# A change to a kernel

A Trainium2 kernel in Tile. Each change is traced through the code before it is run; then its result is given, and at the end why.

## The inputs

From the reference program:

~~~python
D_MODEL = 1024
BATCH = 1
SEQ = 1024
DEPTH = 1
HEAD_DIM = 64
N_Q_HEADS = 8
N_KV_HEADS = 2
Q_REP = N_Q_HEADS // N_KV_HEADS
ATTN_WIDTH = N_Q_HEADS * HEAD_DIM
KV_WIDTH = N_KV_HEADS * HEAD_DIM
WINDOW = 128
ATTN_BLOCK = 128
N_GMLP_GROUPS = 8
GMLP_WIDTH = D_MODEL - ATTN_WIDTH
GMLP_GROUP_DIM = GMLP_WIDTH // N_GMLP_GROUPS
CHUNK = 128
MIX_WIDTH = ATTN_WIDTH + GMLP_WIDTH
IN_WIDTH = ATTN_WIDTH + 2 * KV_WIDTH + 2 * GMLP_WIDTH
N_EXPERTS = 32
TOP_K = 4
D_FF = D_MODEL
SWIGLU_LIMIT = 7.0
SWIGLU_ALPHA = 1.702
MOE_BLOCK = 128
LN_EPS = 1e-5
DEEPNORM_ALPHA = (2.0 * DEPTH) ** 0.25
DEEPNORM_BETA = (8.0 * DEPTH) ** -0.25
NEG_INF = -1e30
kernel_name = "hybrid_swa_sink_gmlp_moe_deepnorm"
~~~

The reference program's inputs, by name, type and shape:

~~~text
x: float32 [1, 1024, 1024]
w_in: float32 [1, 1024, 1792]
b_in: float32 [1, 1792]
sinks: float32 [1, 8]
ln_v_g: float32 [1, 512]
ln_v_b: float32 [1, 512]
w_spatial: float32 [1, 8, 128, 128]
b_spatial: float32 [1, 8, 128]
w_out: float32 [1, 1024, 1024]
b_out: float32 [1, 1024]
ln1_g: float32 [1, 1024]
ln1_b: float32 [1, 1024]
w_router: float32 [1, 1024, 32]
b_router: float32 [1, 32]
w_gate: float32 [1, 32, 1024, 1024]
b_gate: float32 [1, 32, 1024]
w_up: float32 [1, 32, 1024, 1024]
b_up: float32 [1, 32, 1024]
w_down: float32 [1, 32, 1024, 1024]
b_down: float32 [1, 32, 1024]
ln2_g: float32 [1, 1024]
ln2_b: float32 [1, 1024]
~~~

## The kernel

This version passes the check below. Parts that the changes do not touch are left out, as marked.

~~~python
import math
from contextlib import ExitStack
import concourse.bass as bass
import concourse.tile as tile
from concourse import mybir
from concourse._compat import with_exitstack
F32 = mybir.dt.float32
F32R = mybir.dt.float32r
F16 = mybir.dt.float16
I32 = mybir.dt.int32
AF = mybir.ActivationFunctionType
OP = mybir.AluOpType
AX = mybir.AxisListType
PSUM = bass.MemoryType.PSUM
DRAM = bass.MemoryType.DRAM
S, D, NB = 1024, 1024, 8
ALPHA = 2.0 ** 0.25
EPS = 1e-5
NEG = -1e30
SENT = -3.0e38
BIG = 3.0e38
NE = 32
# ... lines 23 to 27 left out
XB, WB, RB, GB, LALD = 1, 3, 6, 4, (2, 4)
# ... lines 29 to 32 left out
class Layer:
    def __init__(self, tc, ctx, a):
        self.tc, self.nc, self.a = tc, tc.nc, a
        self.base = ctx.enter_context(tc.tile_pool(name="base", bufs=1))
        self.dram = ctx.enter_context(tc.tile_pool(name="dram", bufs=1, space=DRAM))
    def consts(self):
        nc, p, a = self.nc, self.base, self.a
        self.iden = p.tile([128, 128], F32, name="iden")
        ones = p.tile([128, 128], F32, name="ones")
        nc.gpsimd.memset(ones, 1.0)
        nc.gpsimd.affine_select(self.iden, ones, pattern=[[-1, 128]], compare_op=OP.is_equal, fill=0.0,
                                base=0, channel_multiplier=1)
        self.amask = p.tile([128, 2, 128], F32, name="amask")
        nc.gpsimd.memset(self.amask, 0.0)
        nc.gpsimd.affine_select(self.amask[:, 0], self.amask[:, 0], pattern=[[1, 128]], compare_op=OP.is_gt,
                                fill=NEG, base=0, channel_multiplier=-1)
        nc.gpsimd.affine_select(self.amask[:, 1], self.amask[:, 1], pattern=[[-1, 128]], compare_op=OP.is_ge,
                                fill=NEG, base=0, channel_multiplier=1)
# ... lines 51 to 54 left out
        self.mhalf = p.tile([128, 8], F32, name="mhalf")
# ... lines 56 to 61 left out
        nc.gpsimd.affine_select(self.below, self.ones16, pattern=[[1, 128]], compare_op=OP.is_gt, fill=0.0,
                                base=0, channel_multiplier=-1)
        self.iota1 = p.tile([128, 256], F16, name="iota1")
        nc.gpsimd.iota(self.iota1, pattern=[[1, 256]], base=1, channel_multiplier=0,
                       allow_small_or_imprecise_dtypes=True)
        self.dummy = p.tile([128, 2], F32, name="dummy")
        nc.gpsimd.iota(self.dummy[:, 0:1], pattern=[[1, 1]], base=S, channel_multiplier=1,
                       allow_small_or_imprecise_dtypes=True)
        nc.gpsimd.tensor_scalar(self.dummy[:, 1:2], self.dummy[:, 0:1], -1.0, None, op0=OP.mult)
        self.tri = p.tile([96, 32], F32, name="tri")
        self.ibd = p.tile([96, 96], F32, name="ibd")
        nc.sync.dma_start(self.ibd, a["slots"])
        for g in range(3):
            gs = slice(32 * g, 32 * g + 32)
            nc.gpsimd.affine_select(self.tri[gs], ones[gs, 0:32], pattern=[[-1, 32]], compare_op=OP.is_gt,
                                    fill=0.0, base=0, channel_multiplier=1)
        self.ecol = p.tile([32, 1], F16, name="ecol")
        nc.gpsimd.iota(self.ecol, pattern=[[1, 1]], base=0, channel_multiplier=1,
                       allow_small_or_imprecise_dtypes=True)
        self.LG = p.tile([128, NB, 36], F32, name="LG")
        nc.gpsimd.memset(self.LG, SENT)
        self.T8 = p.tile([128, NB, 8], F32, name="T8")
        nc.gpsimd.memset(self.T8, SENT)
        self.M = p.tile([128, NB, NE], F16, name="M")
        self.cum = p.tile([128, NB + 1, NE], F16, name="cum")
        nc.gpsimd.memset(self.cum[:, 0], 0.0)
        self.TS = p.tile([96, NB, 128], F16, name="TS")
        self.FH = p.tile([128, NB], F32, name="FH")
# ... lines 90 to 289 stand in the diff
            nc.vector.tensor_add(st[:, 4], st[:, 3], st[:, 2])
            nc.vector.reciprocal(st[:, 4], st[:, 4])
# ... lines 292 to 299 stand in the diff
                for z in range(2):
# ... lines 301 to 341 stand in the diff
            nc.vector.tensor_add(x[:, cs], PO.pop((b, n)), x[:, cs])
            if n == 0:
                HT[b] = pb.tile([128, 2, 6], F32, name="bn", bufs=2), pb.tile([128, 4], F32, name="mv", bufs=2)
            nc.vector.bn_stats(HT[b][0][:, n], x[:, cs])
            if n:
                self.scale1(*HT[b])
        def norm1(b):
            x = XB[b]
            st, mv = HT.pop(b)
            self.scale2(mv)
# ... lines 352 to 387 stand in the diff
            lg = self.LG[:, b, 0:NE]
            nc.vector.tensor_add(lg, p2[:, :32], brow)
            t8 = pb.tile([128, 8], F32, name="t8", bufs=2)
            nc.vector.max(t8, lg)
            gt = pb.tile([128, 44], F32, name="gt", bufs=1)
            nc.vector.tensor_scalar(gt[:, 32:33], t8[:, 0:1], -1.0, None, op0=OP.mult)
            nc.scalar.activation(gt[:, 0:32], lg, AF.Exp, bias=gt[:, 32:33])
            nc.scalar.activation(gt[:, 36:40], t8[:, 0:4], AF.Exp, bias=gt[:, 32:33], accum_out=gt[:, 33:34])
            nc.vector.tensor_copy(self.T8[:, b, 0:4], t8[:, 0:4])
            mr = pb.tile([128, 36], F32, name="mr", bufs=2)
            nc.vector.match_replace(out=mr, in_to_replace=self.T8[:, b], in_values=self.LG[:, b], imm_value=BIG)
            mk = self.M[:, b]
            nc.vector.tensor_scalar(mk, mr[:, 0:NE], 1.0e38, None, op0=OP.is_gt)
            nc.vector.tensor_add(self.cum[:, b + 1], self.cum[:, b], mk)
            TK[b] = gt
        def route4(b):
            gt, mk = TK.pop(b), self.M[:, b]
            p3 = ps.tile([128, 512], F32, name="psc", bufs=2)
            nc.tensor.matmul(p3[:, :32], self.below, mk, start=True, stop=False)
            nc.tensor.matmul(p3[:, :32], self.ones16, self.cum[:, b], start=False, stop=True)
            nc.vector.reciprocal(gt[:, 34:35], gt[:, 33:34])
            nc.vector.scalar_tensor_tensor(gt[:, 0:32], gt[:, 0:32], gt[:, 34:35], mk, op0=OP.mult, op1=OP.mult)
            sk = TK[b] = pb.tile([128, 96], F16, name="sk", bufs=2)
            nc.vector.tensor_copy(sk[:, 32:64], gt[:, 0:32])
            nc.vector.tensor_sub(gt[:, 0:32], gt[:, 0:32], sk[:, 32:64])
            nc.vector.tensor_scalar(sk[:, 64:96], gt[:, 0:32], G2S, None, op0=OP.mult)
            nc.vector.scalar_tensor_tensor(sk[:, 0:32], p3[:, :32], 1.0, mk, op0=OP.add, op1=OP.mult)
        def route5(b):
# ... lines 416 to 455 stand in the diff
        nc.gpsimd.memset(self.V[:, :, :, 1:2], 1.0)
        nc.gpsimd.iota(self.V[:, :, :, 0:1], pattern=[[128, NB], [0, NE], [0, 1]], base=0, channel_multiplier=1,
                       allow_small_or_imprecise_dtypes=True)
        self.PP = p.tile([128, NB, NE], F16, name="PP")
        w = p.tile([96, 8], F32, name="rkw")
        row = p.tile([128, NE], F32, name="crow")
        tot = p.tile([128, 3, NE], F16, name="tot")
        nc.vector.tensor_copy(tot, self.cum[:, NB:NB + 1].to_broadcast([128, 3, NE]))
        pr = ps.tile([128, 512], F32, name="pr", bufs=2)
        nc.tensor.matmul(pr[:, :NE], self.ones16, tot[:, 0], start=True, stop=True)
        nc.tensor.matmul(pr[:96, 64:65], tot.rearrange("p a e -> p (a e)"), self.ones16[:, 0:1], start=True, stop=True)
        nc.vector.tensor_copy(row, pr[:, :NE])
        nc.vector.tensor_copy(w[:, 0:1], pr[:96, 64:65])
        eq = p.tile([96, NE], F32, name="eq")
        nc.vector.scalar_tensor_tensor(eq, row[:96], w[:, 0:1], self.tri, op0=OP.is_equal, op1=OP.mult)
        nc.vector.scalar_tensor_tensor(eq, row[:96], w[:, 0:1], eq, op0=OP.is_gt, op1=OP.add,
                                       accum_out=w[:, 1:2])
        perm = p.tile([96, 96], F16, name="perm")
        nc.vector.tensor_scalar(perm, self.ibd, w[:, 1:2], None, op0=OP.is_equal)
        cnt = p.tile([32, 1], F16, name="cnt")
        nc.vector.tensor_copy(cnt, w[:32, 0:1])
        pe = ps.tile([128, 512], F32, name="pr", bufs=2)
# ... lines 478 to 488 left out
        for g in range(2):
            pv = ps.tile([128, 4, 128], F32, name="pv", bufs=2)
# ... lines 491 to 495 left out
    def moe(self):
        tc, nc, a, pm, ps = self.tc, self.nc, self.a, self.pw, self.psm
# ... lines 498 to 506 left out
        def rows_of(j):
            oh = OH.pop(j)
            pt = ps.tile([128, 512], F32, name="pt", bufs=2)
# ... lines 510 to 513 left out
        def index(j):
            for o, m in subs(j):
                t = pm.tile([128, 4], F32, name="ixf", bufs=4)
                nc.vector.tensor_copy(t[:m], PT.pop((j, o))[:m])
                ix = IDX[j, o] = pm.tile([128, 1], I32, name="ix", bufs=16)
                nc.vector.scalar_tensor_tensor(t[:m, 0:1], t[:m, 1:2], self.dummy[:m, 1:2], t[:m, 0:1],
                                               op0=OP.mult, op1=OP.add)
                nc.vector.tensor_scalar(ix[:m], t[:m, 0:1], self.dummy[:m, 0:1], None, op0=OP.add)
                gw = GW[j, o] = pm.tile([128, 1], F32, name="gw", bufs=16)
                nc.vector.scalar_tensor_tensor(gw[:m], t[:m, 3:4], 1.0 / G2S, t[:m, 2:3], op0=OP.mult, op1=OP.add)
# ... lines 524 to 528 left out
        XP = {}
        def xpose(j, o, m):
# ... lines 531 to 533 left out
            for z in range(2):
                pt = XP[j, o, z] = ps.tile([128, 8, 128], F16, name="pt", bufs=2)
# ... lines 536 to 541 left out
        pieces, at = [], {}
# ... lines 543 to 553 left out
        RAW, W, OH, PT, PG = {}, {}, {}, {}, {}
        nfl = [0]
        self.FL = self.pm.tile([128, NFL], F32, name="FL")
        def load(i):
            if not 0 <= i < len(pieces):
                return
            kind, j, hf = pieces[i]
# ... lines 561 to 568 left out
                w = RAW[i, z] = pm.tile([128, 4, 512], F32, name="raw", bufs=RB)
# ... lines 570 to 585 left out
        def bc(t, c0, nf, n):
            return t[:, c0:c0 + nf, None].to_broadcast([128, nf, n])
# ... lines 588 to 630 left out
        YP = {}
        def turn(j, o, m):
            for g in range(2):
                pt = YP[j, o, g] = ps.tile([128, 4, 128], F32, name="pt", bufs=2)
                for i in range(4):
                    nc.tensor.transpose(pt[:m, i], YT[j][:, 4 * g + i, o:o + m], self.iden)
# ... lines 637 to 698 left out
    def rescue(self):
        tc, nc, a, pm = self.tc, self.nc, self.a, self.pm
        with tc.tile_pool(name="psq", bufs=1, space=PSUM) as ps:
# ... lines 702 to 708 left out
            pt = ps.tile([128, 512], F32, name="pa", bufs=1)
# ... lines 710 to 719 left out
        with tc.If(some > 0):
            with tc.tile_pool(name="rq", bufs=1) as p, tc.tile_pool(name="psq2", bufs=1, space=PSUM) as ps:
# ... lines 722 to 742 left out
                with tc.For_i(0, NE, 1) as j:
# ... lines 744 to 747 left out
                    at = p.tile([128, 1], F32, name="at")
# ... lines 749 to 752 left out
                    nk = nc.values_load(nblk[0:1, bass.ds(j, 1)], min_val=0, max_val=NB)
# ... lines 754 to 756 left out
    def block(self, p, ps, vj, pj, at, e, bi):
# ... lines 758 to 760 left out
        nc.vector.tensor_scalar(at, at, 128.0, None, op0=OP.add)
# ... lines 762 to 764 left out
        pt = ps.tile([128, 512], F32, name="pa", bufs=1)
# ... lines 766 to 774 left out
        x = p.tile([128, D], F32, name="xr")
        nc.gpsimd.indirect_dma_start(out=x, out_offset=None, in_=self.h32,
                                     in_offset=bass.IndirectOffsetOnAxis(ap=ix, axis=0))
        def turn(src, name):
            dst = p.tile([128, NB, 128], F32, name=name)
            for g in range(2):
                pp = ps.tile([128, 4, 128], F32, name="pb", bufs=2)
                for i in range(4):
                    nc.tensor.transpose(pp[:, i], src(4 * g + i), self.iden)
                nc.vector.tensor_copy(dst[:, 4 * g:4 * g + 4], pp)
            return dst
        def product(kind, hf, rhs, name):
            w = p.tile([128, 8, 512], F32, name="w", bufs=2)
            nc.sync.dma_start(w, a["w_" + kind][bass.ds(e, 1), hf].rearrange("o p k c -> p (o k) c"))
            pp = ps.tile([128, 4, 128], F32, name=name, bufs=1)
# ... lines 790 to 793 left out
        def bc(c):
            return bi[:, c:c + 4, None].to_broadcast([128, 4, 128])
        xT = turn(lambda i: x[:, 128 * i:128 * i + 128], "xT")
        hid = p.tile([128, 8, 128], F32, name="hd")
        for hf in range(2):
            pg = product("g", hf, xT, "pg")
# ... lines 800 to 817 left out
    def final(self):
        nc, a, p = self.nc, self.a, self.pf
        x = [p.tile([128, D], F32, name=f"x{b}") for b in range(NB)]
        st = p.tile([128, NB, 2, 6], F32, name="bn")
# ... lines 822 to 830 left out
        def scale(b):
# ... lines 832 to 834 left out
            else:
                nc.vector.tensor_scalar(col(3, b), col(0, b), col(2, b), -1.0, op0=OP.mult, op1=OP.mult)
                nc.scalar.activation(x[b], x[b], AF.Identity, scale=col(2, b), bias=col(3, b))
        def mul(b):
            if b not in self.BY_DVE:
                nc.vector.tensor_mul(x[b], x[b], self.l2g)
        def add(b):
# ... lines 842 to 844 left out
        for b in range(NB):
            nc.sync.dma_start(x[b], self.acc[128 * b:128 * b + 128])
        for i in range(NB + 3):
            for f, d in ((stats, 0), (scale, 1), (mul, 2), (add, 3)):
                if 0 <= i - d < NB:
                    f(i - d)
    def scale1(self, st, mv):
        nc = self.nc
        nc.vector.bn_aggr(mv[:, 0:2], st)
        nc.vector.tensor_scalar(mv[:, 1:2], mv[:, 1:2], EPS, None, op0=OP.add)
        nc.gpsimd.tensor_tensor(mv[:, 2:3], mv[:, 1:2], self.mhalf[:, 0:1], op=OP.pow)
    def scale2(self, mv):
        self.nc.vector.tensor_scalar(mv[:, 3:4], mv[:, 0:1], mv[:, 2:3], -1.0, op0=OP.mult, op1=OP.mult)
    def run(self):
# ... lines 859 to 870 stand in the diff
                self.l2g = self.pm.tile([128, D], F32, name="l2g")
                self.l2b = self.pm.tile([128, D], F32, name="l2b")
                with tc.tile_pool(name="pw", bufs=1) as self.pw, tc.tile_pool(name="psm", bufs=1, space=PSUM) as self.psm:
                    self.moe()
                with tc.tile_pool(name="pf", bufs=1) as self.pf:
                    self.final()
                    self.rescue()
@with_exitstack
def hybrid_layer(ctx, tc, a):
    Layer(tc, ctx, a).run()
def lay(x, w_in, b_in, sinks, ln_v_g, ln_v_b, w_spatial, b_spatial, w_out, b_out, ln1_g, ln1_b, w_router, b_router, w_gate, b_gate,
        w_up, b_up, w_down, b_down, ln2_g, ln2_b):
    import numpy as np
    c = np.ascontiguousarray
# ... lines 885 to 899 stand in the diff
    d["bs_rep"] = c(np.repeat(b_spatial[0].reshape(4, 2, 128).transpose(1, 0, 2), 64, axis=0))
    rows = np.concatenate([qperm, np.arange(512, 1024)])
    d["w_o"] = c(w_out[0][rows].reshape(8, 128, 8, 128).transpose(2, 1, 0, 3))
    d["b_out"], d["ln1_g"], d["ln1_b"], d["b_router"] = c(b_out), c(ln1_g), c(ln1_b), c(b_router)
    d["w_r"] = c(w_router[0].reshape(8, 128, 32).transpose(1, 0, 2))
    for n, w in (("w_g", w_gate), ("w_u", w_up), ("w_d", w_down)):
        d[n] = c(w[0].reshape(NE, 8, 128, 2, 512).transpose(0, 3, 2, 1, 4))
    bias = np.stack([b_gate[0], b_up[0], b_down[0]], 1).reshape(NE, 24, 128)
    d["b_e"] = c(bias.transpose(0, 2, 1))
    slots = np.full((3, 32, 3, NE), -1.0, np.float32)
    for g in range(3):
        slots[g, :, g] = ORDER
    d["slots"] = slots.reshape(96, 96)
    d["ln2_g"], d["ln2_b"] = c(ln2_g), c(ln2_b)
    return d
def kernel(**inputs):
    import numpy as np
    import concourse.bacc as bacc
    from concourse.bass_utils import run_bass_kernel_spmd
    arrays = lay(**{k: np.asarray(v) for k, v in inputs.items()})
# ... lines 920 to 926 left out
~~~

## The check

Each version is built for the chip and then run in the instruction-level simulator with its race detector on. The run must end, and the outputs must be finite and agree with the reference within bounds. A version can fail by a data race, a semaphore race, a deadlock, NaN or inf, wrong values, a read of memory that it has not written, or a refusal by the build. The simulator fills memory that was never written with NaN and refuses most reads of bytes that still belong to an earlier tile. Tile gives a tile its slot at its first write; tiles of one tag take their slots in the order in which the code first writes them, while other ready work may be reordered; a deadlock over slots is found when the kernel is built.

## Change 1, to the kernel above

~~~diff
--- before.py
+++ after.py
@@ -90,200 +90,254 @@
         self.htab = self.dram.tile([S + 128, 2 * D], F16, name="htab")
         self.h32 = self.dram.tile([S + 128, D], F32, name="h32")
         self.acc = self.dram.tile([S + 128, D], F32, name="acc")
-    def load_consts_a(self):
-        nc, p, a = self.nc, self.keep, self.a
-        self.bT = p.tile([128, 9], F32, name="bT")
-        nc.gpsimd.dma_start(self.bT, a["b_t"])
-        self.sink = p.tile([128, 8], F32, name="sink")
-        nc.gpsimd.dma_start(self.sink, a["sink"].to_broadcast([128, 8]))
     def row(self, pool, name, n, eng=None):
         t = pool.tile([128, n], F32, name=name)
         (eng or self.nc.gpsimd).dma_start(t, self.a[name].to_broadcast([128, n]))
         return t
-    def phase_a(self):
+    def mixer(self):
         tc, nc, a = self.tc, self.nc, self.a
-        p = self.keep
-        pa = self.pa
-        ps = self.psa
-        self.q = p.tile([128, 4, S], F32, name="q")
-        self.kbd = p.tile([128, 2, S], F32, name="kbd")
-        self.v = p.tile([128, NB, 128], F32, name="v")
-        self.u = p.tile([128, 4, S], F32, name="u")
-        self.g = p.tile([128, NB, 512], F32, name="g")
+        keep = self.keep
+        self.q = keep.tile([128, 4, S], F32, name="q")
+        self.kbd = keep.tile([128, 2, S], F32, name="kbd")
+        self.v = keep.tile([128, NB, 128], F32, name="v")
+        self.u = keep.tile([128, 4, S], F32, name="u")
+        self.g = keep.tile([128, NB, 512], F32, name="g")
+        self.stages()
+        with ExitStack() as right:
+            def pool(n):
+                return right.enter_context(tc.tile_pool(name=n, bufs=1, side="right"))
+            self.px, self.pl, self.pwt = pool("px"), pool("pl"), pool("pwt")
+            raw = ExitStack()
+            self.prw = raw.enter_context(tc.tile_pool(name="prw", bufs=1, side="right"))
+            self.project(raw)
+        self.pb = self.left.enter_context(tc.tile_pool(name="pb", bufs=1))
+        self.blocks()
+    def project(self, raw):
+        tc, nc, a = self.tc, self.nc, self.a
+        px, pl, pwt, prw, ps = self.px, self.pl, self.pwt, self.prw, self.ps
         nc.gpsimd.memset(self.kbd[0:64, 1], 0.0)
         nc.gpsimd.memset(self.kbd[64:128, 0], 0.0)
-        zero = pa.tile([128, S], F32, name="zero")
+        ORD = ["q0", "q1", "q2", "q3", "k", "v", "g0", "g1", "u0", "u1", "u2", "u3"]
+        TCOL = {"q0": 0, "q1": 1, "q2": 2, "q3": 3, "k": 4, "v": 5, "u0": 6, "u1": 7, "u2": 8, "u3": 9}
+        seq = [(h, pc) for h in range(2) for pc in ORD]
+        RW, W, XR, xh, xl = {}, {}, {}, {}, {}
+        def load_w(i):
+            pc = seq[i][1]
+            if pc in TCOL:
+                t = prw.tile([128, 8, 128], F32, name="rw", bufs=5)
+                nc.sync.dma_start(t, a["w_t"][TCOL[pc]])
+                RW[i] = [t]
+            else:
+                RW[i] = []
+                for z in range(2):
+                    t = prw.tile([128, 4, 256], F32, name="rw", bufs=5)
+                    nc.sync.dma_start(t, a["w_m"][int(pc[1]), z])
+                    RW[i].append(t)
+        def split_w(i):
+            W[i] = []
+            for t in RW.pop(i):
+                s = list(t.shape)
+                wh = pwt.tile(s, F32R, name="wh", bufs=3)
+                wl = pwt.tile(s, F32R, name="wl", bufs=3)
+                m = s[1] // 2
+                for k in (slice(0, m), slice(m, 2 * m)):
+                    nc.scalar.activation(wh[:, k], t[:, k], AF.Copy)
+                    nc.vector.tensor_sub(wl[:, k], t[:, k], wh[:, k].bitcast(F32))
+                W[i].append((wh, wl))
+        def load_x(h, k):
+            t = XR[h, k] = prw.tile([128, 2, 512], F32, name="rw", bufs=5)
+            nc.sync.dma_start(t, a["x_t"][h, :, k:k + 2])
+        def split_x(h, k):
+            r = XR[h, k & ~1][:, k & 1]
+            t = xh[h, k] = px.tile([128, 512], F32R, name="xh", bufs=10)
+            nc.scalar.activation(t, r, AF.Copy)
+            l = xl[h, k] = px.tile([128, 512], F32R, name="xl", bufs=10)
+            nc.vector.tensor_sub(l, r, t.bitcast(F32))
+        def t_mm(i):
+            h = seq[i][0]
+            (wh, wl), = W.pop(i)
+            pt = ps.tile([128, 512], F32, name="psp", bufs=2)
+            for k in range(8):
+                nc.tensor.matmul(pt, wh[:, k], xh[h, k], start=(k == 0), stop=False)
+                nc.tensor.matmul(pt, wh[:, k], xl[h, k], start=False, stop=False)
+                nc.tensor.matmul(pt, wl[:, k], xh[h, k], start=False, stop=(k == 7))
+            return pt
+        def t_out(i, pt):
+            h, pc = seq[i]
+            c = TCOL[pc]
+            hs = slice(512 * h, 512 * h + 512)
+            if pc[0] == "q":
+                nc.scalar.activation(self.q[:, c, hs], pt, AF.Identity, bias=self.bT[:, c:c + 1])
+            elif pc == "k":
+                for z in range(2):
+                    zs = slice(64 * z, 64 * z + 64)
+                    nc.vector.tensor_scalar(self.kbd[zs, z, hs], pt[zs], self.bT[zs, c:c + 1], None, op0=OP.add)
+            elif pc == "v":
+                vt = pl.tile([128, 4, 128], F32, name="vt", bufs=1)
+                nc.scalar.activation(vt.rearrange("p a b -> p (a b)"), pt, AF.Identity, bias=self.bT[:, c:c + 1])
+                def back():
+                    pv = ps.tile([128, 4, 128], F32, name="pst", bufs=2)
+                    for t in range(4):
+                        nc.tensor.transpose(pv[:, t], vt[:, t], self.iden)
+                    nc.vector.tensor_copy(self.v[:, 4 * h:4 * h + 4], pv)
+                slots.setdefault(i + 1, []).append(back)
+            else:
+                nc.scalar.activation(self.u[:, c - 6, hs], pt, AF.Gelu_apprx_tanh, bias=self.bT[:, c:c + 1])
+        def m_block(i, t, w):
+            h, pc = seq[i]
+            b, n = 4 * h + t, int(pc[1])
+            pm = ps.tile([128, 512], F32, name="psp", bufs=2)
+            ts = slice(128 * t, 128 * t + 128)
+            for k in range(8):
+                wh, wl = w[k // 4]
+                nc.tensor.matmul(pm[:, :256], xh[h, k][:, ts], wh[:, k % 4], start=(k == 0), stop=False)
+                nc.tensor.matmul(pm[:, :256], xl[h, k][:, ts], wh[:, k % 4], start=False, stop=False)
+                nc.tensor.matmul(pm[:, :256], xh[h, k][:, ts], wl[:, k % 4], start=False, stop=(k == 7))
+            g = self.g[:, b, 256 * n:256 * n + 256]
+            nc.vector.tensor_add(g, pm[:, :256], self.bvg[:, 256 * n:256 * n + 256])
+            nc.scalar.activation(g, g, AF.Gelu_apprx_tanh)
+        LN = {}
+        def bc(x):
+            return x[:, :, None].to_broadcast([128, 8, 64])
+        def ln1(b):
+            g = self.g[:, b].rearrange("p (a d) -> p a d", d=64)
+            st = pl.tile([128, 4, 8], F32, name="lnst", bufs=4)
+            sq = pl.tile([128, 8, 64], F32, name="lnsq", bufs=2)
+            LN[b] = g, st, sq
+            nc.vector.tensor_reduce(st[:, 0], g, axis=AX.X, op=OP.add)
+            nc.vector.tensor_scalar(st[:, 1], st[:, 0], 1.0 / 64, None, op0=OP.mult)
+            nc.vector.tensor_sub(g, g, bc(st[:, 1]))
+            nc.scalar.activation(sq, g, AF.Square)
+        def ln2(b):
+            g, st, sq = LN[b]
+            nc.vector.tensor_reduce(st[:, 2], sq, axis=AX.X, op=OP.add)
+            nc.vector.tensor_scalar(st[:, 2], st[:, 2], 1.0 / 64, EPS, op0=OP.mult, op1=OP.add)
+            nc.gpsimd.tensor_tensor(st[:, 3], st[:, 2], self.mhalf, op=OP.pow)
+        def ln3(b):
+            g, st, sq = LN.pop(b)
+            nc.vector.tensor_mul(g, g, bc(st[:, 3]))
+            nc.gpsimd.tensor_mul(self.g[:, b], self.g[:, b], self.lvg)
+            nc.gpsimd.tensor_add(self.g[:, b], self.g[:, b], self.lvb)
+        slots = {}
+        def later(i, f, *x):
+            slots.setdefault(i, []).append(lambda: f(*x))
+        P = len(ORD)
+        for h in range(2):
+            i0 = P * h + ORD.index("g1") + 1
+            for j in range(2):
+                for b in (4 * h + 2 * j, 4 * h + 2 * j + 1):
+                    later(i0 + j, ln1, b)
+                    later(i0 + j + 1, ln2, b)
+                    later(i0 + j + 2, ln3, b)
+            slots[i0 + 1].sort(key=lambda f: 0)
+        for f, i in ((lambda: self.softmax(0), P + 1), (lambda: self.weigh(0), P + 2), (lambda: self.gate(0), P + 4),
+                     (lambda: self.turn(0), P + 3), (lambda: self.attend_mm(0), P + 5), (lambda: self.attend_ml(0), P + 5)):
+            slots.setdefault(i, []).append(f)
+        load_w(0)
+        for k in range(0, 8, 2):
+            load_x(0, k)
+        load_w(1)
+        self.small_loads(pl)
+        split_w(0)
+        for k in range(8):
+            split_x(0, k)
+        split_w(1)
+        load_w(2)
+        load_w(3)
+        n = len(seq)
+        self.t4 = None
+        for i, (h, pc) in enumerate(seq):
+            if i + 2 < n:
+                split_w(i + 2)
+            if i + 4 < n:
+                load_w(i + 4)
+            if i == P - 4:
+                for k in range(0, 4, 2):
+                    load_x(1, k)
+            if i == P - 2:
+                split_x(1, 0)
+                split_x(1, 1)
+            if i == P - 2:
+                for k in range(4, 8, 2):
+                    load_x(1, k)
+            if i == n - 2:
+                raw.close()
+                self.start_out()
+            if pc in TCOL:
+                pt = t_mm(i)
+                t_out(i, pt)
+            else:
+                w = W.pop(i)
+                for t in range(4):
+                    m_block(i, t, w)
+            if i == P - 1:
+                for k in range(2, 8):
+                    split_x(1, k)
+            for f in slots.pop(i, []):
+                f()
+        for i in sorted(slots):
+            for f in slots[i]:
+                f()
+    def small_loads(self, pl):
+        nc, a, p = self.nc, self.a, self.pk
+        self.bvg = self.row(pl, "b_g", 512)
+        self.lvg = self.row(pl, "ln_vg", 512)
+        self.lvb = self.row(pl, "ln_vb", 512)
+        zero = p.tile([128, 4, 2, 256], F32, name="s", bufs=1).rearrange("p a b c -> p (a b c)")[:, :D]
         nc.gpsimd.memset(zero, 0.0)
         nc.gpsimd.dma_start(self.htab[S:], zero.bitcast(F16))
         nc.gpsimd.dma_start(self.h32[S:], zero)
         nc.gpsimd.dma_start(self.acc[S:], zero)
-        xh, xl = {}, {}
-        def load_x(h):
-            xr = pa.tile([128, 8, 512], F32, name="raw", bufs=1)
-            for k in range(0, 8, 2):
-                nc.sync.dma_start(xr[:, k:k + 2], a["x_t"][h, :, k:k + 2])
-            return xr
-        def split_x(h, xr, k):
-            t = pa.tile([128, 512], F32R, name="xh", bufs=10)
-            nc.scalar.activation(t, xr[:, k], AF.Copy)
-            xh[h, k] = t
-            l = pa.tile([128, 512], F32R, name="xl", bufs=10)
-            nc.vector.tensor_sub(l, xr[:, k], t.bitcast(F32))
-            xl[h, k] = l
-        def load_w(pc):
-            kind, c0, n = pc
-            if kind == "T":
-                w = pa.tile([128, 8, 128 * n], F32, name="rw", bufs=2)
-                for i in range(n):
-                    nc.sync.dma_start(w[:, :, 128 * i:128 * i + 128], a["w_t"][c0 + i])
-            else:
-                w = pa.tile([128, 8, 320], F32, name="rw", bufs=2)
-                nc.sync.dma_start(w, a["w_m"][c0])
-            return w
-        def split_w(pc, w):
-            n = w.shape[2]
-            wh = pa.tile([128, 8, n], F32R, name="wh", bufs=2)
-            wl = pa.tile([128, 8, n], F32R, name="wl", bufs=2)
-            for k in range(0, 8, 4):
-                nc.scalar.activation(wh[:, k:k + 4], w[:, k:k + 4], AF.Copy)
-                nc.vector.tensor_sub(wl[:, k:k + 4], w[:, k:k + 4], wh[:, k:k + 4].bitcast(F32))
-            return wh, wl
-        PIECES = [("T", 0, 2), ("T", 2, 2), ("T", 4, 1), ("M", 0, 0), ("M", 1, 0), ("T", 5, 2), ("T", 7, 2)]
-        seq = [(h, pc) for h in range(2) for pc in PIECES]
-        self.bvg = self.row(pa, "b_vg", 640)
-        self.lvg = self.row(pa, "ln_vg", 512)
-        self.lvb = self.row(pa, "ln_vb", 512)
-        raw = {0: load_w(PIECES[0])}
-        xr = {0: load_x(0)}
-        raw[1] = load_w(PIECES[1])
-        W = {0: split_w(PIECES[0], raw[0])}
-        for k in range(8):
-            split_x(0, xr[0], k)
-        def t_chunk(h, pc, i, wh, wl):
-            c = pc[1] + i
-            pt = ps.tile([128, 512], F32, name="pt", bufs=4)
-            cs = slice(128 * i, 128 * i + 128)
-            for k in range(8):
-                nc.tensor.matmul(pt, wh[:, k, cs], xh[h, k], start=(k == 0), stop=False)
-                nc.tensor.matmul(pt, wh[:, k, cs], xl[h, k], start=False, stop=False)
-                nc.tensor.matmul(pt, wl[:, k, cs], xh[h, k], start=False, stop=(k == 7))
-            hs = slice(512 * h, 512 * h + 512)
-            if c < 4:
-                nc.scalar.activation(self.q[:, c, hs], pt, AF.Identity, bias=self.bT[:, c:c + 1])
-            elif c == 4:
-                for z in range(2):
-                    zs = slice(64 * z, 64 * z + 64)
-                    nc.vector.tensor_scalar(self.kbd[zs, z, hs], pt[zs], self.bT[zs, c:c + 1], None, op0=OP.add)
-            else:
-                nc.scalar.activation(self.u[:, c - 5, hs], pt, AF.Gelu_apprx_tanh, bias=self.bT[:, c:c + 1])
-        def m_block(h, pc, t, wh, wl):
-            b = 4 * h + t
-            pm = ps.tile([128, 512], F32, name="pt", bufs=4)
-            ts = slice(128 * t, 128 * t + 128)
-            for k in range(8):
-                nc.tensor.matmul(pm[:, :320], xh[h, k][:, ts], wh[:, k], start=(k == 0), stop=False)
-                nc.tensor.matmul(pm[:, :320], xl[h, k][:, ts], wh[:, k], start=False, stop=False)
-                nc.tensor.matmul(pm[:, :320], xh[h, k][:, ts], wl[:, k], start=False, stop=(k == 7))
-            if pc[1] == 0:
-                nc.vector.tensor_add(self.v[:, b], pm[:, :128], self.bvg[:, :128])
-                nc.vector.tensor_add(self.g[:, b, :192], pm[:, 128:320], self.bvg[:, 128:320])
-            else:
-                nc.vector.tensor_add(self.g[:, b, 192:], pm[:, :320], self.bvg[:, 320:])
-                nc.scalar.activation(self.g[:, b], self.g[:, b], AF.Gelu_apprx_tanh)
-                self.ln_v(b)
-        for i, (h, pc) in enumerate(seq):
-            if i + 1 < len(seq):
-                if i + 1 == len(PIECES):
-                    split_x(1, xr[1], 0)
-                    split_x(1, xr[1], 1)
-                W[i + 1] = split_w(seq[i + 1][1], raw.pop(i + 1))
-            if i + 2 < len(seq):
-                raw[i + 2] = load_w(seq[i + 2][1])
-            if i == 1:
-                xr[1] = load_x(1)
-            wh, wl = W.pop(i)
-            if pc[0] == "T":
-                for j in range(pc[2]):
-                    t_chunk(h, pc, j, wh, wl)
-            else:
-                for t in range(4):
-                    m_block(h, pc, t, wh, wl)
-            if i + 1 == len(PIECES):
-                for k in range(2, 8):
-                    split_x(1, xr[1], k)
-    def ln_v(self, b):
-        nc, pa = self.nc, self.pa
-        g = self.g[:, b].rearrange("p (a d) -> p a d", d=64)
-        st = pa.tile([128, 4, 8], F32, name="lnst", bufs=2)
-        sq = pa.tile([128, 8, 64], F32, name="lnsq", bufs=2)
-        def bc(x):
-            return x[:, :, None].to_broadcast([128, 8, 64])
-        nc.vector.tensor_reduce(st[:, 0], g, axis=AX.X, op=OP.add)
-        nc.vector.tensor_scalar(st[:, 1], st[:, 0], 1.0 / 64, None, op0=OP.mult)
-        nc.vector.tensor_sub(g, g, bc(st[:, 1]))
-        nc.scalar.activation(sq, g, AF.Square)
-        nc.vector.tensor_reduce(st[:, 2], sq, axis=AX.X, op=OP.add)
-        nc.vector.tensor_scalar(st[:, 2], st[:, 2], 1.0 / 64, EPS, op0=OP.mult, op1=OP.add)
-        nc.gpsimd.tensor_tensor(st[:, 3], st[:, 2], self.mhalf, op=OP.pow)
-        nc.vector.tensor_mul(g, g, bc(st[:, 3]))
-        nc.gpsimd.tensor_mul(self.g[:, b], self.g[:, b], self.lvg)
-        nc.gpsimd.tensor_add(self.g[:, b], self.g[:, b], self.lvb)
-    def phase_b(self):
-        tc, nc, a = self.tc, self.nc, self.a
-        pb, ps = self.pb, self.psb
-        woh = pb.tile([128, 8, D], F32R, name="woh")
-        wol = pb.tile([128, 8, D], F32R, name="wol")
-        wsT = pb.tile([128, 8, 128], F32, name="wsT")
-        nc.gpsimd.dma_start(wsT, a["ws_t"])
+        nc.gpsimd.dma_start(self.wsT, a["ws_t"])
         for g in range(8):
-            nc.gpsimd.affine_select(wsT[:, g], wsT[:, g], pattern=[[1, 128]], compare_op=OP.is_ge, fill=0.0,
+            nc.gpsimd.affine_select(self.wsT[:, g], self.wsT[:, g], pattern=[[1, 128]], compare_op=OP.is_ge, fill=0.0,
                                     base=0, channel_multiplier=-1)
-        bs = pb.tile([128, 4, 128], F32, name="bs")
-        nc.gpsimd.dma_start(bs, a["bs_rep"])
-        bout = self.row(pb, "b_out", D)
-        l1g = self.row(pb, "ln1_g", D)
-        l1b = self.row(pb, "ln1_b", D)
-        brow = self.row(pb, "b_router", 32)
-        wr = pb.tile([128, 8, 32], F32, name="wr")
-        nc.gpsimd.dma_start(wr, a["w_r"])
-        def wo_piece(n):
-            w = pb.tile([128, 8, 128], F32, name="t4k", bufs=3)
-            nc.sync.dma_start(w, a["w_o"][n])
-            return w
-        def wo_split(n, w):
-            cs = slice(128 * n, 128 * n + 128)
-            nc.scalar.activation(woh[:, :, cs], w, AF.Copy)
-            nc.vector.tensor_sub(wol[:, :, cs], w, woh[:, :, cs].bitcast(F32))
-        P, ST, MX, XB, H = {}, {}, {}, {}, {}
-        def load_xb(b):
-            x = pb.tile([128, D], F32, name="xb", bufs=2)
-            nc.sync.dma_start(x, a["x"][b])
-            nc.scalar.mul(x, x, ALPHA)
-            nc.gpsimd.tensor_add(x, x, bout)
-            XB[b] = x
-        PT, PO, PG, MH, HT, PL, TK = {}, {}, {}, {}, {}, {}, {}
-        def scores(b):
+        nc.gpsimd.dma_start(self.bs, a["bs_rep"])
+    def stages(self):
+        nc, a, p, ps = self.nc, self.a, self.pk, self.ps
+        self.bT = p.tile([128, 10], F32, name="bT")
+        nc.gpsimd.dma_start(self.bT, a["b_t"])
+        self.sink = p.tile([128, 8], F32, name="sink")
+        nc.gpsimd.dma_start(self.sink, a["sink"].to_broadcast([128, 8]))
+        self.wsT = p.tile([128, 8, 128], F32, name="wsT")
+        self.bs = p.tile([128, 4, 128], F32, name="bs")
+        P, ST, PT, PS = {}, {}, {}, {}
+        MX = self.MX = {}
+        def blocks(b):
+            return [(0, b - 1), (1, b)] if b else [(0, b)]
+        def scores_mm(b, c):
             k0 = max(b - 1, 0) * 128
+            nk = 256 if b else 128
+            pp = PS[b, c] = ps.tile([128, 2, 256], F32, name="psc", bufs=2)
+            nc.tensor.matmul(pp[:, :, :nk], self.q[:, c, 128 * b:128 * b + 128], self.kbd[:, :, k0:k0 + nk],
+                             start=True, stop=True)
+        def scores_max(b, c):
             nk = 256 if b else 128
             m0 = self.amask if b else self.amask[:, 1:2]
             m0 = m0.rearrange("p a b -> p (a b)")
-            s = P[b] = pb.tile([128, 4, 2, 256], F32, name="s", bufs=1)
-            st = ST[b] = pb.tile([128, 5, 8], F32, name="st", bufs=2)
-            for c in range(4):
-                pp = ps.tile([128, 2, 256], F32, name="psc", bufs=2)
-                nc.tensor.matmul(pp[:, :, :nk], self.q[:, c, 128 * b:128 * b + 128], self.kbd[:, :, k0:k0 + nk],
-                                 start=True, stop=True)
-                for z in range(2):
-                    i = 2 * c + z
-                    nc.vector.tensor_tensor_reduce(out=s[:, c, z, :nk], in0=pp[:, z, :nk], in1=m0, scale=0.125,
-                                                   scalar=self.sink[:, i:i + 1], op0=OP.add, op1=OP.max,
-                                                   accum_out=st[:, 0, i:i + 1])
+            if c == 0:
+                P[b] = p.tile([128, 4, 2, 256], F32, name="s", bufs=1)
+                ST[b] = p.tile([128, 5, 8], F32, name="st", bufs=2)
+            s, st, pp = P[b], ST[b], PS.pop((b, c))
+            for z in range(2):
+                i = 2 * c + z
+                nc.vector.tensor_tensor_reduce(out=s[:, c, z, :nk], in0=pp[:, z, :nk], in1=m0, scale=0.125,
+                                               scalar=self.sink[:, i:i + 1], op0=OP.add, op1=OP.max,
+                                               accum_out=st[:, 0, i:i + 1])
+        def exps(b):
+            nk = 256 if b else 128
+            s, st = P[b], ST[b]
             nc.vector.tensor_scalar(st[:, 1], st[:, 0], -1.0, None, op0=OP.mult)
             nc.vector.tensor_add(st[:, 2], self.sink, st[:, 1])
             for i in range(8):
                 nc.scalar.activation(s[:, i // 2, i % 2, :nk], s[:, i // 2, i % 2, :nk], AF.Exp, bias=st[:, 1, i:i + 1],
                                      accum_out=st[:, 3, i:i + 1])
             nc.scalar.activation(st[:, 2], st[:, 2], AF.Exp)
+        def softmax(b):
+            for c in range(4):
+                scores_mm(b, c)
+                scores_max(b, c)
+            exps(b)
         def weigh(b):
             nk = 256 if b else 128
             s, st = P[b], ST.pop(b)
@@ -292,8 +346,6 @@
             for i in range(8):
                 nc.vector.tensor_scalar(s[:, i // 2, i % 2, :nk], s[:, i // 2, i % 2, :nk], st[:, 4, i:i + 1], None,
                                         op0=OP.mult)
-        def blocks(b):
-            return [(0, b - 1), (1, b)] if b else [(0, b)]
         def turn(b):
             s = P.pop(b)
             for i, kb in blocks(b):
@@ -301,41 +353,84 @@
                     pp = ps.tile([128, 4, 128], F32, name="pst", bufs=2)
                     for c in range(4):
                         nc.tensor.transpose(pp[:, c], s[:, c, z, 128 * i:128 * i + 128], self.iden)
-                    t = PT[b, i, z] = pb.tile([128, 4, 128], F32, name="pT", bufs=4)
+                    t = PT[b, i, z] = p.tile([128, 4, 128], F32, name="pT", bufs=4)
                     nc.scalar.copy(t, pp)
-        def attend(b):
-            mh, ml = MX[b]
-            po = ps.tile([128, 4, 128], F32, name="pso", bufs=2)
+        def mixed(b):
+            if b not in MX:
+                MX[b] = (p.tile([128, 8, 128], F32R, name="mh", bufs=2), p.tile([128, 8, 128], F32R, name="ml", bufs=2))
+            return MX[b]
+        def attend_mm(b):
+            mh, ml = mixed(b)
+            po = PS[b] = ps.tile([128, 4, 128], F32, name="pso", bufs=2)
             n = len(blocks(b))
             for i, kb in blocks(b):
                 for z in range(2):
                     nc.tensor.matmul(po[64 * z:64 * z + 64], self.v[:, kb, 64 * z:64 * z + 64], PT.pop((b, i, z)),
                                      start=(i == 0), stop=(i == n - 1))
             nc.scalar.copy(mh[:, 0:4], po)
-            nc.vector.tensor_sub(ml[:, 0:4], po, mh[:, 0:4].bitcast(F32))
+        def attend_ml(b):
+            mh, ml = MX[b]
+            nc.vector.tensor_sub(ml[:, 0:4], PS.pop(b), mh[:, 0:4].bitcast(F32))
         def gate(b):
-            mh = pb.tile([128, 8, 128], F32R, name="mh", bufs=2)
-            ml = pb.tile([128, 8, 128], F32R, name="ml", bufs=2)
-            MX[b] = mh, ml
+            mh, ml = mixed(b)
             pg = ps.tile([128, 4, 128], F32, name="pso", bufs=2)
             for i in range(4):
                 for z in range(2):
                     gr = 2 * i + z
-                    nc.tensor.matmul(pg[64 * z:64 * z + 64, i], self.g[:, b, 64 * gr:64 * gr + 64], wsT[:, gr],
+                    nc.tensor.matmul(pg[64 * z:64 * z + 64, i], self.g[:, b, 64 * gr:64 * gr + 64], self.wsT[:, gr],
                                      start=True, stop=True)
-            sg = pb.tile([128, 4, 128], F32, name="sg", bufs=1)
-            nc.vector.tensor_add(sg, pg, bs)
+            sg = p.tile([128, 4, 128], F32, name="sg", bufs=1)
+            nc.vector.tensor_add(sg, pg, self.bs)
             nc.vector.tensor_mul(sg, sg, self.u[:, :, 128 * b:128 * b + 128])
             nc.scalar.copy(mh[:, 4:8], sg)
             nc.vector.tensor_sub(ml[:, 4:8], sg, mh[:, 4:8].bitcast(F32))
+        for f in (scores_mm, scores_max, exps, softmax, weigh, turn, attend_mm, attend_ml, gate):
+            setattr(self, f.__name__, f)
+    def start_out(self):
+        tc, nc, a = self.tc, self.nc, self.a
+        pt = self.pt = self.left.enter_context(tc.tile_pool(name="pt", bufs=1))
+        XB = self.XB = {}
+        def load_xb(b):
+            XB[b] = pt.tile([128, D], F32, name="xb", bufs=2)
+            nc.sync.dma_start(XB[b], a["x"][b])
+        def wo_piece(m):
+            w = pt.tile([128, 8, 128], F32, name="t4k", bufs=3)
+            nc.sync.dma_start(w, a["w_o"][m])
+            return w
+        self.load_xb, self.wo_piece = load_xb, wo_piece
+        self.wo = [wo_piece(m) for m in range(3)]
+        load_xb(0)
+    def blocks(self):
+        nc, a = self.nc, self.a
+        pb, pt, ps = self.pb, self.pt, self.ps
+        XB, MX = self.XB, self.MX
+        woh = [pb.tile([128, 8, 512], F32R, name=f"woh{n}") for n in range(2)]
+        wol = [pb.tile([128, 8, 512], F32R, name=f"wol{n}") for n in range(2)]
+        bout = self.row(pb, "b_out", D, nc.scalar)
+        l1g = self.row(pb, "ln1_g", D)
+        l1b = self.row(pb, "ln1_b", D)
+        brow = self.row(pb, "b_router", 32)
+        wr = pb.tile([128, 8, 32], F32, name="wr")
+        nc.gpsimd.dma_start(wr, a["w_r"])
+        def wo_split(m):
+            w = self.wo[m]
+            n, cs = m // 4, slice(128 * (m % 4), 128 * (m % 4) + 128)
+            nc.scalar.activation(woh[n][:, :, cs], w, AF.Copy)
+            nc.vector.tensor_sub(wol[n][:, :, cs], w, woh[n][:, :, cs].bitcast(F32))
+            if m + 3 < 8:
+                self.wo.append(self.wo_piece(m + 3))
+        H, PO, HT, PL, TK = {}, {}, {}, {}, {}
+        def xb_mul(b):
+            nc.scalar.mul(XB[b], XB[b], ALPHA)
+        def xb_add(b):
+            nc.gpsimd.tensor_add(XB[b], XB[b], bout)
         def out_mm(b, n):
             mh, ml = MX[b]
-            cs = slice(512 * n, 512 * n + 512)
             po = PO[b, n] = ps.tile([128, 512], F32, name="psp", bufs=2)
-            for k in range(8):
-                nc.tensor.matmul(po, mh[:, k], woh[:, k, cs], start=(k == 0), stop=False)
-                nc.tensor.matmul(po, ml[:, k], woh[:, k, cs], start=False, stop=False)
-                nc.tensor.matmul(po, mh[:, k], wol[:, k, cs], start=False, stop=(k == 7))
+            for k in (4, 5, 6, 7, 0, 1, 2, 3):
+                nc.tensor.matmul(po, mh[:, k], woh[n][:, k], start=(k == 4), stop=False)
+                nc.tensor.matmul(po, ml[:, k], woh[n][:, k], start=False, stop=False)
+                nc.tensor.matmul(po, mh[:, k], wol[n][:, k], start=False, stop=(k == 3))
         def out_add(b, n):
             x = XB[b]
             cs = slice(512 * n, 512 * n + 512)
@@ -352,36 +447,39 @@
             nc.scalar.activation(x, x, AF.Identity, scale=mv[:, 2:3], bias=mv[:, 3:4])
             nc.gpsimd.tensor_mul(x, x, l1g)
         def norm2(b):
+            nc.vector.tensor_add(XB[b], XB[b], l1b)
+        def norm3(b):
             h = XB[b]
-            nc.vector.tensor_add(h, h, l1b)
-            hi = pb.tile([128, 2, D], F16, name="t4k", bufs=3)
+            hi = pt.tile([128, 2, D], F16, name="t4k", bufs=3)
             nc.scalar.activation(hi[:, 0], h, AF.Copy, scale=HS)
             nc.vector.scalar_tensor_tensor(hi[:, 1], h, HS, hi[:, 0], op0=OP.mult, op1=OP.subtract,
                                            accum_out=self.FH[:, b:b + 1])
             rows = slice(128 * b, 128 * b + 128)
             nc.sync.dma_start(self.htab[rows], hi.rearrange("p a d -> p (a d)"))
             nc.sync.dma_start(self.h32[rows], h)
-            ha = pb.tile([128, D], F32, name="t4k", bufs=3)
+            ha = pt.tile([128, D], F32, name="t4k", bufs=3)
             nc.gpsimd.tensor_scalar(ha, h, ALPHA, None, op0=OP.mult)
             nc.sync.dma_start(self.acc[rows], ha)
         def route1(b):
             h = XB.pop(b)
-            hT = H[b] = pb.tile([128, 8, 128], F32, name="t4k", bufs=3)
+            hT = H[b] = pt.tile([128, 8, 128], F32, name="t4k", bufs=3)
             for n in range(2):
-                pp = ps.tile([128, 4, 128], F32, name="pst", bufs=2)
+                pp = ps.tile([128, 4, 128], F32, name="psc", bufs=2)
                 for c in range(4):
                     k = 4 * n + c
                     nc.tensor.transpose(pp[:, c], h[:, 128 * k:128 * k + 128], self.iden)
                 nc.scalar.copy(hT[:, 4 * n:4 * n + 4], pp)
         def route2(b):
             hT = H.pop(b)
-            pl = ps.tile([128, 512], F32, name="psc", bufs=2)
+            pp = PL[b] = ps.tile([128, 512], F32, name="pst", bufs=2)
             for k in range(8):
                 gs = slice(32 * (k % 4), 32 * (k % 4) + 32)
-                nc.tensor.matmul(pl[gs, :128], wr[:, k], hT[:, k], start=(k < 4), stop=(k >= 4),
+                nc.tensor.matmul(pp[gs, :128], wr[:, k], hT[:, k], start=(k < 4), stop=(k >= 4),
                                  tile_position=(0, 32 * (k % 4)))
-            lp = PL[b] = pb.tile([128, 128], F32, name="lp", bufs=1)
-            nc.vector.tensor_copy(lp, pl[:, :128])
+        def route2b(b):
+            lp = pb.tile([128, 128], F32, name="lp", bufs=1)
+            nc.vector.tensor_copy(lp, PL[b][:, :128])
+            PL[b] = lp
         def route3(b):
             p2 = ps.tile([128, 512], F32, name="psc", bufs=2)
             nc.tensor.matmul(p2[:, :32], PL.pop(b), self.i4, start=True, stop=True)
@@ -416,40 +514,56 @@
             p4 = ps.tile([128, 1024], F16, name="psc", bufs=2)
             nc.tensor.transpose(p4[:96, :128], TK.pop(b), self.iden16)
             nc.vector.tensor_copy(self.TS[:, b], p4[:96, :128])
-        w = [wo_piece(0), wo_piece(1)]
-        load_xb(0)
-        scores(0)
-        for n in range(8):
-            wo_split(n, w[n])
-            if n + 2 < 8:
-                w.append(wo_piece(n + 2))
-        weigh(0)
-        gate(0)
-        turn(0)
-        attend(0)
-        load_xb(1)
+        s = self
+        wo_split(0)
+        wo_split(1)
+        for c in range(4):
+            s.scores_mm(1, c)
+            s.scores_max(1, c)
+            if c % 2:
+                wo_split(2 + c // 2)
+        s.exps(1)
+        xb_mul(0)
+        xb_add(0)
+        for m in range(4, 8):
+            wo_split(m)
         for b in range(NB + 2):
             def do(f, blk, *x):
                 if 0 <= blk < NB:
                     f(blk, *x)
-            do(scores, b + 1)
+            if b:
+                do(s.scores_mm, b + 1, 0)
+                do(s.scores_mm, b + 1, 1)
+                do(s.scores_max, b + 1, 0)
+                do(s.scores_max, b + 1, 1)
             do(norm1, b - 1)
+            if b:
+                do(xb_mul, b)
+                do(xb_add, b)
+                do(s.attend_ml, b)
             do(route2, b - 2)
+            if b:
+                do(s.scores_mm, b + 1, 2)
+                do(s.scores_mm, b + 1, 3)
+                do(s.scores_max, b + 1, 2)
+                do(s.scores_max, b + 1, 3)
+                do(s.exps, b + 1)
+            do(route2b, b - 2)
+            do(norm2, b - 1)
             do(out_mm, b, 0)
-            do(weigh, b + 1)
             do(out_add, b, 0)
+            do(s.weigh, b + 1)
+            do(norm3, b - 1)
             do(route3, b - 2)
-            do(gate, b + 1)
-            do(norm2, b - 1)
+            do(s.gate, b + 1)
             do(out_mm, b, 1)
-            do(turn, b + 1)
+            do(route1, b - 1)
+            do(s.turn, b + 1)
+            do(out_add, b, 1)
             do(route4, b - 2)
-            do(out_add, b, 1)
-            do(route1, b - 1)
-            do(attend, b + 1)
+            do(s.attend_mm, b + 1)
             do(route5, b - 2)
-            if b:
-                do(load_xb, b + 1)
+            do(s.load_xb, b + 1)
     def rank(self):
         nc, p, ps = self.nc, self.pm, self.psr
         self.V = p.tile([128, NB, NE, 4], F16, name="V")
@@ -859,12 +973,11 @@
         tc = self.tc
         with tc.manual_schedule():
             self.consts()
-            with tc.tile_pool(name="keep", bufs=1) as self.keep:
-                self.load_consts_a()
-                with tc.tile_pool(name="pa", bufs=1) as self.pa, tc.tile_pool(name="psa", bufs=1, space=PSUM) as self.psa:
-                    self.phase_a()
-                with tc.tile_pool(name="pb", bufs=1) as self.pb, tc.tile_pool(name="psb", bufs=1, space=PSUM) as self.psb:
-                    self.phase_b()
+            with ExitStack() as self.left:
+                self.keep = self.left.enter_context(tc.tile_pool(name="keep", bufs=1))
+                self.pk = self.left.enter_context(tc.tile_pool(name="pk", bufs=1))
+                self.ps = self.left.enter_context(tc.tile_pool(name="psx", bufs=1, space=PSUM))
+                self.mixer()
             with tc.tile_pool(name="pm", bufs=1) as self.pm:
                 with tc.tile_pool(name="psr", bufs=1, space=PSUM) as self.psr:
                     self.rank()
@@ -885,15 +998,15 @@
     x = x[0]
     w_in, b_in = w_in[0], b_in[0]
     qperm = np.concatenate([np.r_[64 * i:64 * i + 64, 64 * (4 + i):64 * (4 + i) + 64] for i in range(4)])
-    cols_t = np.concatenate([qperm, np.arange(512, 640), np.arange(768, 1280)])
-    cols_m = np.concatenate([np.arange(640, 768), np.arange(1280, 1792)])
+    cols_t = np.concatenate([qperm, np.arange(512, 1280)])
+    cols_m = np.arange(1280, 1792)
     d = {}
     d["x"] = c(x.reshape(8, 128, 1024))
     d["x_t"] = c(x.T.reshape(8, 128, 2, 512).transpose(2, 1, 0, 3))
-    d["w_t"] = c(w_in[:, cols_t].reshape(8, 128, 9, 128).transpose(2, 1, 0, 3))
-    d["w_m"] = c(w_in[:, cols_m].reshape(8, 128, 2, 320).transpose(2, 1, 0, 3))
-    d["b_t"] = c(b_in[cols_t].reshape(9, 128).T)
-    d["b_vg"] = c(b_in[cols_m][None])
+    d["w_t"] = c(w_in[:, cols_t].reshape(8, 128, 10, 128).transpose(2, 1, 0, 3))
+    d["w_m"] = c(w_in[:, cols_m].reshape(2, 4, 128, 2, 256).transpose(3, 0, 2, 1, 4))
+    d["b_t"] = c(b_in[cols_t].reshape(10, 128).T)
+    d["b_g"] = c(b_in[cols_m][None])
     d["sink"] = c(sinks[0].reshape(2, 4).T.reshape(1, 8))
     d["ln_vg"], d["ln_vb"] = c(ln_v_g), c(ln_v_b)
     d["ws_t"] = c(w_spatial[0].transpose(2, 0, 1))
~~~

### Trace

1. The diff in order, without judgement.
 - `load_consts_a`, `phase_a`, `ln_v` and `phase_b` go; `mixer`, `project`, `small_loads`, `stages`, `start_out` and `blocks` replace them.
 - `project`: pools `px` (`xh`, `xl`, 10 bufs each), `pl`, `pwt` (`wh`, `wl`, 3 bufs each) and `prw` (`rw`, 5 bufs). PSUM tags are `psp` and `pst`.
 - `v` moves from the M pieces to a T piece with transposes back; `g` is now two pieces of 256 columns, each loaded as two tiles `[128, 4, 256]`.
 - LayerNorm is cut into `ln1`, `ln2` and `ln3`, queued in `slots`; block 0 of attention is queued there too.
 - `stages`: `scores_mm`, `scores_max`, `attend_mm`, `attend_ml` and others; tags `s`, `st`, `pT`, `mh`, `ml`, `sg`.
 - `start_out` and `blocks`: pool `pt` (`xb`, `t4k`), halves `woh`/`wol`, `norm3`, `route2b`, a new loop order.
 - `run` and `lay`: new pool nesting; `w_t` has 10 columns of pieces, `w_m` has a z axis, `b_t` has 10 columns, `b_g` replaces `b_vg`.

2. Do layouts agree? `cols_t` is 512 + 768 = 1280 = 10·128. Piece 5 is columns 640..767 (v), pieces 6..9 are 768..1279 (u), so `self.u[:, c - 6, hs]` is right. `w_m` after `.transpose(3, 0, 2, 1, 4)` has shape (n, z, 128, 4, 256), and `w[k // 4]`, `wh[:, k % 4]` pick row block k. The v transposes turn `[feature, token]` into `[token, feature]` for `self.v[:, 4 * h:4 * h + 4]`. Closed.

3. PSUM: `psp`, `pst`, `psc` and `pso` have two slots of at most 2 KiB each, 8 banks in all. The Trainium skill gives 8 banks per partition. `out_mm` begins at k = 4 with `start=(k == 4)` and ends at `stop=(k == 3)`, so each group begins with its clearing matmul. Closed.

4. SBUF in bytes per partition.
 - `keep`: 61440. `pk`: 64+32+4096+2048+8192+320+8192+8192+8192+2048 = 41376.
 - `px`: 40960. `pwt`: 24576. `pl`: 2048+512+4096+6144 = 12800. `prw`: 20480. Sum in `project`: 201632.
 - In `blocks`: `keep` + `pk` + `pt` (20480) + `pb` (65536+12288+2816 = 80640) = 203936.
 - Visible `base` tiles, with the hidden masks taken at natural sizes, come to about 8640. The second sum is about 212576 against about 208 KiB. It fits, but some base tiles are left out, so the total cannot be closed exactly.

5. `rw`, 5 slots. The start writes w0 and four x tiles (5); `load_w(1)` waits for `split_w(0)`, which runs on other engines and needs neither w1 nor anything behind it on the sync queue. At i = 10 live tiles are 13, 14, x2, x4, x6 after `split_x(1, 0)` and `split_x(1, 1)` free x0: five. `xh` holds 8 + 2, and the other six splits follow the last matmuls of h = 0. `rw` and `xh` close.

6. `wh`/`wl`, 3 slots. The loop does `split_w(i + 2)` before the matmuls of piece i. With T pieces, one tile each: i = 0 has W0, W1, W2, exactly three. Pieces 6 and 7 are `g0`, `g1`, and each takes two tiles. Is there room?
 - i = 4: W4, W5 and W6a fill three. W6b waits for W4, freed by `t_mm(4)`. That needs a `psp` slot, the one of `t_mm(2)`, whose `t_out(2)` stands earlier on its queue. Progress.
 - i = 5: W5, W6a, W6b are live. W7a waits for `t_mm(5)`, which takes the `psp` slot of `t_mm(3)`, already emptied by `t_out(3)`. Progress.
 - W7b then needs W6a released.

7. When is W6a released? `m_block` has t outside: `for t in range(4): m_block(i, t, w)`, and each call reads `wl, wh = w[k // 4]` for all k. So W6a is read last in `m_block(6, 3)`. The binding in the code is `wh, wl = w[k // 4]`; the order of names quoted just before is corrected here and changes nothing.
 - `m_block(6, 0)` takes the `psp` slot of `t_mm(4)`, emptied by the `tensor_scalar` of `t_out(4)` before `split_w(7)`.
 - `m_block(6, 1)` needs the slot of `t_mm(5)`, emptied by `t_out(5)`: `nc.scalar.activation(vt...)`, written after `split_w(7)` on the scalar queue.
 - On that queue stands `nc.scalar.activation(wh[:, k], t[:, k], AF.Copy)` for W7b, which waits for W6a.
 - Later `m_block`s also need `nc.vector.tensor_add(g, pm[:, :256], ...)`, behind the `tensor_sub` of W7b on the vector queue.
 Cycle: W7b copy → W6a release → `m_block(6, 3)` → `psp` slot → `t_out(5)` → W7b copy. The Trainium skill states that ScalarE and VectorE queues are strict FIFO, so the hardware cannot step over the blocked copy.

8. Could the builder move `t_out(5)` ahead of the blocked split? Ready work may be reordered in general, and then the cycle would vanish. But the body stands under `with tc.manual_schedule():`, whose name points to written order being kept. Its exact effect is not printed. The old code fits written order: two of `split_x` early and six late against 10 slots, and `split_w(i + 1)` against 2 slots.

9. LayerNorm tags: at i0 + 1 the list has `ln2` of the first pair before `ln1` of the second, so the two `lnsq` slots are free in order. `lnst` has four. Closed.

10. Attention block 0: `softmax(0)` at i = 13 takes the one `s` slot after `zero`, whose readers are three DMAs. `turn(0)` at 15 pops `P`; `gate(0)` at 16 and `attend_mm(0)` at 17 share `MX[0]` through `mixed`. `attend_ml(0)` follows. `scores_max(1, 0)` takes `s` only after `turn(0)`. Closed.

11. `blocks`: `wo_split` order 0, 1, 2, 3, 4..7, those up to m = 4 appending piece m + 3 into three `t4k` slots after their own split. `xb`: `load_xb(b + 1)` follows `route1(b - 1)`, the last reader of the older tile. `pso`: `attend_mm(b + 1)` is held until `attend_ml` in the next trip, with `gate` using the other slot. `pst`: `route2` is emptied by `route2b` before `turn`. Closed by those lines.

12. `raw.close()` at i = 22: the last `split_w(23)` ran at i = 21, so no `rw` tile is still to be read by later code. `start_out` may then take the space. Closed.

13. Weighing: layouts, PSUM and later tags hold. The `wh`/`wl` slots cannot hold W6 and half of W7 when the code writes them in the given order, and the cycle is independent of timing if written order is kept. Space is the lesser doubt. The forecast is a deadlock over the `wh`/`wl` and `psp` slots, found when the kernel is built, with a pass left open only if the builder lifts `t_out(5)` over the split.

Verdict before the run: it deadlocks (chance of passing: 36 in 100).

### Result

The version deadlocked.

~~~text
DeadlockException: Deadlock detected!
Tile wh_414 (needed by I-416, InstActivation from kernel.py::144) is waiting for a slot of tag 'wh' (without tag= or offset=, a tile's tag is its name) of pool 'pwt' (bufs=3); all of that tag's slots are held by wh_367, wh_373, wh_408.
Tile psp_484 (needed by I-485, InstMatmult from kernel.py::193) is waiting for a slot of tag 'psp' (without tag= or offset=, a tile's tag is its name) of pool 'psx' (bufs=2); all of that tag's slots are held by psp_422, psp_457.
Tile rw_693 (needed by I-694, InstDMACopy from kernel.py::128) is waiting for a slot of tag 'rw' (without tag= or offset=, a tile's tag is its name) of pool 'prw' (bufs=5); all of that tag's slots are held by rw_339, rw_379, rw_420, rw_455, rw_577.
If the tiles on a line above must be live at the same time, raise bufs= for their tag or give some of them another tag.
  line 1036, in kernel: with tile.TileContext(nc) as tc:
~~~

## Trying a fix

Step 7 found this cycle: `wh_414` is the second half of piece 7, and `wh_367`, `wh_373`, `wh_408` are piece 6's halves and piece 7's first. `psp_484` is `m_block(6, 1)`. Space allows no more slots, so splits have to wait until live tiles number three at most.

~~~diff
--- before.py
+++ after.py
@@ -247,7 +247,12 @@
         n = len(seq)
         self.t4 = None
+        def split_ahead(i):
+            while RW and min(RW) <= i + 2:
+                j = min(RW)
+                if sum(len(x) for x in W.values()) + len(RW[j]) > 3:
+                    break
+                split_w(j)
         for i, (h, pc) in enumerate(seq):
-            if i + 2 < n:
-                split_w(i + 2)
+            split_ahead(i)
             if i + 4 < n:
                 load_w(i + 4)
@@ -271,4 +276,5 @@
                 for t in range(4):
                     m_block(i, t, w)
+            split_ahead(i)
             if i == P - 1:
                 for k in range(2, 8):
~~~

Piece 6 is now split after the matmuls of 4, pieces 7 and 8 after those of 6, piece 9 after those of 7, and likewise in the second half. Every `wh` slot is then freed by instructions written earlier. Raw tiles stay longer, yet `rw` peaks at five, at i = 4, 6, 10 and 11. No space is added. The unclosed SBUF total and faults hidden behind the early deadlock remain the risk. Chance of passing: 80 in 100.

The patched version passed the check.

The pass bears out the cycle; the patched version was not run on a chip. The patch cures the fault. It also gives up an overlap: piece 7's split no longer runs ahead of piece 6's matmuls. Moving piece 6's split was more order than needed, since step 6 found progress there. The forecast's list for `rw` is incomplete: "at i = 4, 6, 10 and 11" leaves out the opening and i = 16 and 18. No run tested the two calls of `split_ahead` separately.

## Why change 1 failed

The rule: nothing that the last reader of a slot depends on, PSUM evacuations included, may stand on an in-order queue behind the instruction that refills the slot, or behind one that waits for that refill. The reader itself may be written later on another engine's queue, as `t_mm(4)` is for W6b in step 6. It follows from slots given in the order of first writes and from the scalar and vector queues being kept in written order under `tc.manual_schedule()`. Before the change each piece was one `wh` tile against two slots, and `split_w` for piece i + 1 followed all the matmuls of piece i - 1.

On a chip. The build stops while the instructions are being ordered, so no program exists and nothing reaches a chip.

The trace in hindsight. Step 7 decided it, and the message bears out its cycle. Step 8 rested partly on a guess about `manual_schedule`; the result settles that `t_out(5)` was not lifted over the split. Step 13 words the shortage wrongly: the three slots do hold W6 and half of W7, as the message shows, and it is the second half of W7 that finds no slot. Step 5's closing of `rw` stands, since the wait for `rw_693` only follows from the blocked split. Step 4's space doubt rested on left-out base tiles; the patch changes no pool, tile size or `bufs`, and the patched version passed, so the doubt falls.

To carry over. When a prefetch counted in pieces meets a piece that takes two tiles, count the tag's slots per tile, and check that nothing the last reader of the reused slot depends on, PSUM evacuations included, stands on an engine's queue behind the waiting instruction or behind one that waits for it.
